# A change to a kernel

A Trainium2 kernel in raw Bass. Each change is traced through the code before it is run; then its result is given, and at the end why.

## The inputs

From the reference program:

~~~python
D_MODEL = 2048
BATCH = 1
SEQ = 256
DEPTH = 2
CHUNK = 64
D_MIX = D_MODEL
N_MIXERS = 4
GROUP_W = D_MIX // N_MIXERS
LRU_HEADS = 4
LRU_BLOCK = GROUP_W // LRU_HEADS
LRU_CONV = 4
LRU_C = 8.0
SCONV_W = 3
GLA_HEADS = 4
GLA_DK = GROUP_W // (2 * GLA_HEADS)
GLA_DV = GROUP_W // GLA_HEADS
GLA_RANK = 16
GLA_TAU = 16.0
ATT_HEADS = 4
ATT_HD = GROUP_W // ATT_HEADS
ATT_PREV_CHUNKS = 8
ATT_BAND = ATT_PREV_CHUNKS + 1
REL_CLIP = 256
N_GROUPS = 4
EXPERTS_PER_GROUP = 4
N_EXPERTS = N_GROUPS * EXPERTS_PER_GROUP
TOP_K = 2
D_EXPERT = D_MODEL // 4
LN_EPS = 1e-5
RMS_EPS = 1e-6
DN_ALPHA = (2 * DEPTH) ** 0.25
DN_BETA = (8 * DEPTH) ** -0.25
IN_SPLITS = (GROUP_W, GROUP_W,
             GROUP_W, GROUP_W, GROUP_W,
             GLA_HEADS * GLA_DK, GLA_HEADS * GLA_DK, GROUP_W, GROUP_W, GLA_RANK,
             GROUP_W, GROUP_W, GROUP_W)
D_IN = sum(IN_SPLITS)
SPLIT_POINTS = tuple(int(p) for p in np.cumsum(IN_SPLITS)[:-1])
~~~

The reference program's inputs, by name, type and shape:

~~~text
x: float32 [1, 256, 2048]
ln0_g: float32 [2048]
ln0_b: float32 [2048]
w_in: float32 [2, 2048, 5648]
conv_a_w: float32 [2, 4, 512]
conv_a_b: float32 [2, 512]
lru_wa: float32 [2, 4, 128, 128]
lru_ba: float32 [2, 512]
lru_wx: float32 [2, 4, 128, 128]
lru_bx: float32 [2, 512]
lru_lam: float32 [2, 512]
conv_b_w: float32 [2, 3, 512]
gla_wa2: float32 [2, 16, 256]
gla_ba2: float32 [2, 256]
gla_norm_w: float32 [2, 512]
att_rel_bias: float32 [2, 4, 513]
w_out: float32 [2, 2048, 2048]
ln1_g: float32 [2, 2048]
ln1_b: float32 [2, 2048]
w_rg: float32 [2, 2048, 4]
b_rg: float32 [2, 4]
w_re: float32 [2, 2048, 16]
b_re: float32 [2, 16]
w_gate: float32 [2, 16, 2048, 512]
w_up: float32 [2, 16, 2048, 512]
w_down: float32 [2, 16, 512, 2048]
ln2_g: float32 [2, 2048]
ln2_b: float32 [2, 2048]
~~~

## The kernel

This version passes the check below. Parts that the changes do not touch are left out, as marked.

~~~python
from contextlib import ExitStack
import itertools
import numpy as np
import concourse.bass as bass
from concourse import mybir
F32 = mybir.dt.float32
F32R = mybir.dt.float32r
I32 = mybir.dt.int32
U32 = mybir.dt.uint32
ALU = mybir.AluOpType
ACT = mybir.ActivationFunctionType
AX = mybir.AxisListType
P = 128
# ... lines 14 to 28 left out
        self.sem, self.per_layer = sem, per_layer
    def at(self, layer, k):
        return layer * self.per_layer + k
def trunk(nc, x, ln0_g, ln0_b, w_in, conv_a_w, conv_a_b, lru_wa, lru_ba, lru_wx, lru_bx, lru_lam, conv_b_w,
          gla_wa2, gla_ba2, gla_norm_w, att_rel_bias, w_out, ln1_g, ln1_b, w_rg, b_rg, w_re, b_re,
          w_gate, w_up, w_down, ln2_g, ln2_b, out):
    _, T, D = x.shape
    L, E = w_gate.shape[0], w_gate.shape[1]
    F = w_gate.shape[3]
    KD = D // P
    KF = F // P
    NT = T // P
    CH = 64
    HEADS = 4
    G = w_rg.shape[2]
    NR = G + E
    NB_MAX = 2 * T // BLK + E
    N_IN = len(W_IN)
    N_OUT = D // 512
    NQ = 4 * (N_IN + N_OUT)
# ... lines 49 to 57 left out
    LRU_C, TAU = 8.0, 16.0
    ctx = ExitStack()
    with ctx:
        def sb(name, shape, dt=F32):
            return ctx.enter_context(nc.sbuf_tensor(name, shape, dt))
        def semaphore(name):
            return ctx.enter_context(nc.semaphore(name))
        def signal(name, per_layer):
            return Signal(semaphore(name), per_layer)
# ... lines 67 to 74 left out
        def area(kib, words):
            return room[:, (96 + kib) * KB:(96 + kib) * KB + words]
# ... lines 77 to 92 left out
        c_aT, c_wa2 = area(52, T), area(53, 256)
        c_wca = area(54, KD * 32).rearrange("p (k r) -> p k r", k=KD)
        c_sq, b_p = unit(52), unit(52)
        a_PT = blocks(area(52, HEADS * 384), HEADS)
        c_bcum, c_t1 = area(56, 512), area(58, 512)
        c_rs, b_cv = unit(56), unit(56)
        c_qd, c_ki, c_ke = area(60, 512), area(62, 512), area(64, 512)
        r_g, a_H = unit(60), area(62, 1024)
        r_x, a_kT, b_h = unit(66), unit(66), unit(66)
        r_w = area(70, 1024).rearrange("p (m h j) -> p m h j", m=2, h=HEADS)
        r_d = unit(70)
        c_keT = area(74, 512).rearrange("p (t c) -> p t c", t=NT)
        c_scT = blocks(unit(76), 8)
        a_P = blocks(area(74, HEADS * 384), HEADS)
        c_v, c_g = unit(80), unit(80)
        c_state = area(84, 3 * 256).rearrange("p (n b v) -> p n b v", n=3, b=2)
        a_v = unit(84)
        mix_at = {8: (80, 84), 0: (70, 74), 12: (0, 4), 4: (8, 12)}
        mix_hi = {k: part(f"mix_hi_{k}", [P, 4, T], arena_at + a * 1024) for k, (a, _) in mix_at.items()}
        mix_lo = {k: part(f"mix_lo_{k}", [P, 4, T], arena_at + b * 1024) for k, (_, b) in mix_at.items()}
# ... lines 113 to 119 stand in the diff
        y_hi, y_lo = part("y_hi", [P, 512], arena_at + 48 * 1024), part("y_lo", [P, 512], arena_at + 52 * 1024)
        place = part("place", [P, T], arena_at + 50 * 1024)
        marked, weighed = (area(51, 4 * BLK)[:, i * NT * BLK:(i + 1) * NT * BLK].rearrange("p (t s) -> p t s", t=NT)
                           for i in range(2))
        slot_weight = area(51, 4 * BLK + 1)[:, 4 * BLK:4 * BLK + 1]
        wide = area(74, D)
        hmid, sgate, hmT = area(82, P), area(82, 2 * P)[:, P:2 * P], area(87, 2 * P)[:, P:2 * P]
# ... lines 127 to 139 stand in the diff
        limits = sb("limits", [P, T // BLK - 1])
        slot_of = sb("slot_of", [P, 1])
        stats = sb("stats", [P, NT, 4, 6])
        mv = sb("mv", [P, NT, 2])
        rstd = sb("rstd", [P, NT, 2])
        sums, mean_neg, eps_col = sb("sums", [P, NT, 5]), sb("mean_neg", [P, NT]), sb("eps_col", [P, 1])
        nmax, rsum = sb("nmax", [P, 2, HEADS]), sb("rsum", [P, 2, HEADS])
        blast = sb("blast", [P, 8])
        br = sb("br", [P, NR])
        def small(at, shape):
            n = int(np.prod(shape))
            ap = area(83, 512)[:, at:at + n]
# ... lines 152 to 160 left out
        lg, rank = early(320, (NT, 5, 4)), early(360, (NT, 5, 4))
# ... lines 162 to 174 left out
        norm_rows = sb("norm_rows", [P, 512])
# ... lines 176 to 178 left out
        ps = ctx.enter_context(nc.psum_tensor("ps", [P, 8, 512], F32))
        def banks(b, n):
            return ps[:, b:b + n, :].rearrange("p b n -> p (b n)")
# ... lines 182 to 194 left out
        par_loaded, lnc_loaded, lnc0_loaded = semaphore("par_loaded"), semaphore("lnc_loaded"), semaphore("lnc0_loaded")
# ... lines 196 to 198 left out
        router_loaded = signal("router_loaded", 16 * 4)
        lru_loaded = signal("lru_loaded", 16 * 2)
        gb_in_loaded = semaphore("gb_in_loaded")
        gb1_loaded = signal("gb1_loaded", 32)
# ... lines 203 to 207 left out
        sc_last, last_added, std_last = (
            signal("sc_last", 4 * NT), signal("last_added", 4 * NT), signal("std_last", NT))
        var_ready, std_ready = semaphore("var_ready"), semaphore("std_ready")
        xn_ready = [semaphore(f"xn_ready_{t}") for t in range(NT)]
        xnT_done, hT_act, hT_dve = (semaphore(n) for n in ("xnT_done", "hT_act", "hT_dve"))
        h_ready = semaphore("h_ready")
        hT_rounded, hT_split = signal("hT_rounded", 5), signal("hT_split", 5)
        z_evac = signal("z_evac", 2 * (N_IN - 1))
        out_first, res_add = signal("out_first", 1), signal("res_add", 2 * N_OUT)
        att_scores, att_max, att_exp, att_prob = (signal(n, 1) for n in ("att_scores", "att_max", "att_exp", "att_prob"))
        att_pT, att_pTs, att_o, att_done = (signal(n, 1) for n in ("att_pT", "att_pTs", "att_o", "att_done"))
        ca_done, ca_evac, la_done, la_abs, la_ln, bc_ready = (
            signal(n, 1) for n in ("ca_done", "ca_evac", "la_done", "la_abs", "la_ln", "bc_ready"))
        exps_ready, qk_ready, sc_zero = (signal(n, 1) for n in ("exps_ready", "qk_ready", "sc_zero"))
        ke_T, ke_evac, gsc_done, gsc_evac = (signal(n, 1) for n in ("ke_T", "ke_evac", "gsc_done", "gsc_evac"))
        kv_done, state_ready, go_done, sq_ready, ms_done, ms_sqrt, rs_done, gla_done = (
            signal(n, 1) for n in ("kv_done", "state_ready", "go_done", "sq_ready", "ms_done", "ms_sqrt", "rs_done",
                                   "gla_done"))
        u_ready, gates_done, gates_free, at_ready, om_ready, mult_ready, lru_done = (
            signal(n, 1) for n in ("u_ready", "gates_done", "gates_free", "at_ready", "om_ready", "mult_ready",
# ... lines 228 to 235 stand in the diff
            signal(n, 1) for n in ("logits_done", "ex_in", "ex_ready", "m_ready", "ranks_done", "tab_ready"))
        rows_zero, gain_spread, hk_ready = semaphore("rows_zero"), signal("gain_spread", 1), signal("hk_ready", NT)
        weighed_ready, place_done, y_rest = semaphore("weighed_ready"), semaphore("place_done"), semaphore("y_rest")
        tab_first = signal("tab_first", 1)
        first_hot, first_gathered, first_rows, first_turned = (
            signal(n, 1) for n in ("first_hot", "first_gathered", "first_rows", "first_turned"))
        hot_ready, xrow_done, xrow_ready, xT_done, xe_ready, gu_done, sg_ready, hm_ready, hmT_done, hmT_ready = (
            semaphore(n) for n in ("hot_ready", "xrow_done", "xrow_ready", "xT_done", "xe_ready", "gu_done",
                                   "sg_ready", "hm_ready", "hmT_done", "hmT_ready"))
        y_done, y_ready, place_ready, sc_done, added = (
            semaphore(n) for n in ("y_done", "y_ready", "place_ready", "sc_done", "added"))
# ... lines 247 to 253 left out
        def load_parameters(eng, l):
            for name, ap in (("conv_a_w", conv_a_w), ("conv_b_w", conv_b_w)):
                r0, n = ROWS[name]
                eng.dma_start(par_rows[l * NROWS + r0:l * NROWS + r0 + n, :],
                              ap[l].rearrange("k (b c) -> (k b) c", c=P)).then_inc(par_loaded, 16)
            for name, ap in (("conv_a_b", conv_a_b), ("lru_ba", lru_ba), ("lru_bx", lru_bx), ("lru_lam", lru_lam),
                             ("gla_ba2", gla_ba2), ("gla_norm_w", gla_norm_w)):
# ... lines 261 to 266 stand in the diff
                s, q = n // 4, n % 4
                if s < N_IN:
                    c0 = W_IN[s][1]
                    src = w_in[l, :, c0:c0 + 512].rearrange("(p k) n -> p k n", k=KD)[:, 4 * q:4 * q + 4, :]
# ... lines 271 to 276 left out
            def load_entry(l):
# ... lines 278 to 284 left out
                if l == 0:
                    for v in range(2 * L):
                        for m in range(2):
                            src = ((ln1_g, ln1_b), (ln2_g, ln2_b))[v % 2][m][v // 2]
                            eng.dma_start(lnc[:, v + 1, m, :], src.rearrange("(p k) -> p k", k=KD)).then_inc(lnc_loaded, 16)
# ... lines 290 to 303 left out
            def load_unit(l, u):
# ... lines 305 to 321 left out
                elif u == 3:
                    eng.wait_ge(w_used.sem, w_used.at(l, NQ - 4))
                elif u == 2:
                    eng.wait_ge(w_used.sem, w_used.at(l, NQ - 2))
                elif u == 7:
                    eng.wait_ge(w_used.sem, w_used.at(l, NQ))
# ... lines 328 to 345 left out
            for l in range(L):
                for m, w in enumerate((lru_wa, lru_wx)):
# ... lines 348 to 356 left out
                for i, v in enumerate((ln1_b, ln1_g)):
                    eng.dma_start(norm_rows[i:P:BLK, :], v[l].rearrange("(c n) -> c n", c=4)).then_inc(gb1_loaded.sem, 16)
                for n in range(18, 40):
                    load_quarter(l, n)
# ... lines 361 to 368 stand in the diff
                    load_quarter(l, n)
                    if n in AHEAD_OF:
# ... lines 371 to 373 left out
                if l + 1 < L:
# ... lines 375 to 378 left out
            eng.wait_ge(h_ready, NT * L + 1)
            eng.dma_start(out[0, 0:P, :], h[:, 0, :]).then_inc(stored, 16)
            for i in range(2):
                sl = slice(i * D // 2, (i + 1) * D // 2)
                eng.wait_ge(h_ready, NT * L + 2 + i)
                eng.dma_start(out[0, P:T, sl], h[:, 1, sl]).then_inc(stored, 16)
            eng.wait_ge(stored, 16 * 3)
        def var_count(n, t):
            return NT * ((n + 1) // 2) + t + 1
# ... lines 388 to 435 left out
        def _(eng):
            def round_w(l, n):
                if n >= 4:
                    eng.wait_ge(w_used.sem, w_used.at(l, n - 3))
                eng.wait_ge(w_loaded[n % UNITS], 16 * (l * (NQ // UNITS) + n // UNITS + 1))
                eng.activation(w_hi[n % 4][:], w_raw(n % UNITS), ACT.Copy).then_inc(w_rounded.sem, 1)
            def root(n, t):
                eng.wait_ge(var_ready, var_count(n, t))
                eng.activation(rstd[:, t, 0:1], rstd[:, t, 1:2], ACT.Sqrt).then_inc(std_ready, 1)
            def transposed(n, c, dst):
                eng.wait_ge(xnT_done, n // 2 * 8 + c + 1)
                for k in (2 * c, 2 * c + 1):
                    last = eng.activation(dst[:, k, :], ps[:, c, (k % 2) * T:(k % 2) * T + T], ACT.Identity,
                                          bias=lnc[:, n, 1, k:k + 1], scale=lnc[:, n, 0, k:k + 1])
                last.then_inc(hT_act, 1)
            def entry(l):
                def rounded(q, k0=0):
# ... lines 453 to 455 left out
                    eng.activation(hT_hi[:, k, :], hT[:, k, :], ACT.Copy).then_inc(hT_rounded.sem, 1)
# ... lines 457 to 474 left out
            for m, v in enumerate((ln0_g, ln0_b)):
                eng.dma_start(lnc[:, 0, m, :], v.rearrange("(p k) -> p k", k=KD)).then_inc(lnc0_loaded, 16)
# ... lines 477 to 483 left out
            for l in range(L):
                def rounds(first, end):
                    for n in range(first, end):
                        round_w(l, n)
# ... lines 488 to 495 left out
                eng.activation(c_aT, ps[:, 4, 0:T], ACT.Copy).then_inc(ca_evac.sem, 1)
# ... lines 497 to 501 left out
                eng.activation(c_t1, c_t1, ACT.Ln, bias=1.0).then_inc(la_ln.sem, 1)
# ... lines 503 to 511 left out
                eng.activation(blast[:], c_bcum.rearrange("p (n c) -> p n c", c=CH)[:, :, CH - 1], ACT.Exp,
                               scale=1.0 / TAU).then_inc(exps_ready.sem, 1)
# ... lines 514 to 517 left out
                eng.activation(c_keT.rearrange("p t c -> p (t c)"), ps[:, 6, :], ACT.Copy).then_inc(ke_evac.sem, 1)
# ... lines 519 to 538 left out
                for b in range(4):
                    last = eng.activation(r_r[:, b * T:b * T + T], r_r[:, b * T:b * T + T], ACT.Exp,
                                          scale=csn[:, l, b:b + 1])
# ... lines 542 to 549 left out
                eng.activation(c_sq, banks(4, 2), ACT.Square).then_inc(sq_ready.sem, 1)
# ... lines 551 to 569 left out
                eng.activation(a_PT, ps[:, 4:8, 0:384], ACT.Copy).then_inc(att_pTs.sem, 1)
                rounds(34, 36)
# ... lines 572 to 574 left out
                eng.activation(mixT[:, 12:16, :].rearrange("p k t -> p (k t)"), banks(4, 2), ACT.Copy
                               ).then_inc(att_done.sem, 1)
                rounds(36, 39)
                def round_mix(k):
                    eng.activation(mix_hi[k][:], mixT[:, k:k + 4, :], ACT.Copy).then_inc(mix_rounded.sem, 1)
                round_mix(8)
                evacuate(8, b_c)
                rounds(39, 41)
                eng.wait_ge(lru_done.sem, lru_done.at(l, 1))
                round_mix(0)
                rounds(41, 43)
                evacuate(9, b_h)
                rounds(43, 47)
                eng.wait_ge(w_used.sem, w_used.at(l, 4 * N_IN))
# ... lines 589 to 614 stand in the diff
                def copy_of(done, count, dst, b, ready):
                    eng.wait_ge(done, count)
                    eng.activation(dst, ps[:, b, 0:dst.shape[1]], ACT.Copy).then_inc(ready, 1)
                copy_of(first_gathered.sem, first_gathered.at(l, 1), xrow, 3, first_rows.sem)
                eng.wait_ge(tab_first.sem, tab_first.at(l, 1))
                g0, nb = expert_row(eng, 1, 0), expert_row(eng, 4, 0)
                with eng.Fori(0, nb) as j:
# ... lines 622 to 627 left out
                    eng.activation(place[:], ps[:, 1, P:P + T], ACT.Copy).then_inc(place_ready, 1)
                    eng.activation(slot_weight, ps[:, 1, P + T:P + T + 1], ACT.Copy)
                    eng.drain()
                    eng.wait_ge(y_done, g + 1)
                    eng.activation(y_hi[:], ps[:, 2, :], ACT.Identity, scale=slot_weight).then_inc(y_ready, 1)
                eng.activation(sums[:, 0, 4:5], eps_col[:], ACT.Sqrt)
                if l + 1 < L:
                    round_w(l + 1, 0)
                for t in range(NT):
                    eng.wait_ge(last_added.sem, last_added.at(l, 4 * t + 4))
                    eng.activation(xrow[:, 0:4], sums[:, t, 0:4], ACT.Copy, scale=-1.0 / D, accum_out=mean_neg[:, t:t + 1])
                    eng.drain()
                    eng.activation(wide, h[:, t, :], ACT.Square, bias=mean_neg[:, t:t + 1], accum_out=sums[:, t, 4:5])
                    eng.drain()
                    eng.activation(rstd[:, t, 0:1], sums[:, t, 4:5], ACT.Sqrt, bias=eps_col[:], scale=1.0 / D
                                   ).then_inc(std_last.sem, 1)
                if l + 1 < L:
                    round_w(l + 1, 1)
                if l + 1 < L:
                    entry(l + 1)
        @block.tensor
        def _(eng):
            def turn(n, early):
                def part(c, t):
                    for k in (2 * c, 2 * c + 1):
# ... lines 653 to 662 stand in the diff
                    part(c, 1).then_inc(xnT_done, 1)
            def keep_busy(n, bank):
                for _ in range(n):
                    eng.matmul(ps[:, bank, 0:P], ones[:], ident[:], start=True, stop=True)
            def after_turn(n):
                eng.wait_ge(hT_act, 2 * n + 1)
                keep_busy(6, 0)
            eng.wait_ge(consts, 1)
            keep_busy(28, 0)
            turn(0, range(8))
            after_turn(0)
            for l in range(L):
                def project(s, first, end, between=None):
# ... lines 676 to 678 left out
                    for q in range(first, end):
# ... lines 680 to 682 left out
                        for ks, o in itertools.product(parts, range(2 if name in TOKEN_MAJOR else 4)):
                            if s == 0 and o == 0:
                                eng.wait_ge(hT_split.sem, hT_split.at(l, q + 2 if q else ks[0] // 2 + 1))
                            for k in ks:
                                kk = 4 * q + k
                                hi, lo = w_hi[n % 4][:, k, :], w_lo[n % UNITS][:, k, :]
                                for j, (x_, w_) in enumerate(((hT_hi, hi), (hT_hi, lo), (hT_lo, hi))):
                                    opens, ends = kk == 0 and j == 0, kk == KD - 1 and j == 2
# ... lines 691 to 697 left out
                            if between and (q, o) in between:
                                between[q, o]()
# ... lines 700 to 706 stand in the diff
                for k in range(KD):
                    c = 32 * (k % 4)
                    last = eng.matmul(ps[c:c + 32, 4, 0:T], c_wca[:, k, :], hT[:, k, :], start=(k < 4), stop=(k >= KD - 4),
                                      tile_position=(0, c))
# ... lines 711 to 719 left out
                for b in range(2):
                    for t in range(NT):
                        last = eng.transpose(ps[:, 6, t * 256 + b * P:t * 256 + b * P + P],
                                             c_ke[:, b * T + t * P:b * T + t * P + P], ident[:])
# ... lines 724 to 793 left out
                for hd in range(HEADS):
                    for c in range(3):
                        last = eng.transpose(ps[:, 4 + hd, c * P:c * P + P], a_P[:, hd, c * P:c * P + P], ident[:])
# ... lines 797 to 804 left out
                    last = eng.matmul(o[:, P:T], v[:, 1, hd * P:hd * P + P], a_PT[:, hd, T:384], start=False, stop=True)
                last.then_inc(att_o.sem, 1)
# ... lines 807 to 831 stand in the diff
                    if c == 0:
                        eng.wait_ge(z_evac.sem, z_evac.at(l, 2 * (N_IN - 1)))
                    elif c >= 2:
                        eng.wait_ge(res_add.sem, res_add.at(l, 2 * (c - 2) + 2))
                    def half(q, t):
# ... lines 837 to 839 left out
                        for k in range(4):
                            hi, lo = w_hi[n % 4][:, k, :], w_lo[n % UNITS][:, k, :]
                            for j, (m, w) in enumerate(((mix_hi[k0], hi), (mix_hi[k0], lo), (mix_lo[k0], hi))):
# ... lines 843 to 845 left out
                    if c < N_OUT - 1:
                        for q in range(4):
                            if c == 0:
                                eng.wait_ge(mix_split.sem, mix_split.at(l, q + 1))
                            elif c == 1 and q == 0:
# ... lines 851 to 871 stand in the diff
                                      start=True, stop=True)
                eng.wait_ge(gb1_loaded.sem, gb1_loaded.at(l, 32))
                for c in (2, 3, 0):
                    spread_gain(c)
                eng.wait_ge(m_ready.sem, m_ready.at(l, 1))
                eng.matmul(ps[:, 1, 0:32], before[:], M[:, 2], start=True, stop=False)
# ... lines 878 to 884 stand in the diff
                        for c in range(4):
                            r0 = BLK * c
                            last = eng.matmul(ps[r0:r0 + BLK, 3, :], hot[:, t, :],
                                              h_k[:, t, 4 * c:4 * c + 4, :],
                                              start=(t == 0), stop=(t == NT - 1), tile_position=(0, r0))
                    last.then_inc(done, 1)
                def turn_rows(ready, count, done):
                    eng.wait_ge(ready, count)
                    for q in range(4):
                        last = eng.transpose(ps[:, 3, q * P:q * P + P], xrow[:, q * P:q * P + P], ident[:])
                    last.then_inc(done, 1)
                def scatter_rows(bank, c, t):
                    r0 = BLK * c
                    for i, y in enumerate((y_hi, y_lo)):
                        last = eng.matmul(ps[:, bank, :], place[r0:r0 + BLK, t * P:t * P + P], y[r0:r0 + BLK, :],
                                          start=(i == 0), stop=(i == 1), tile_position=(r0, 0))
# ... lines 901 to 922 left out
                def expert_block(g, first_unit):
# ... lines 924 to 943 left out
                    eng.transpose(ps[:, 1, 0:P], hmid, ident[:]).then_inc(hmT_done, 1)
                    turn_rows(xrow_ready, g + 1, xT_done)
                    eng.wait_ge(hmT_ready, g + 1)
                    for f in range(KF):
# ... lines 948 to 950 left out
                        for c in range(4):
                            r0 = BLK * c
                            last = eng.matmul(ps[r0:r0 + BLK, 2, :], hmT[:, BLK * f:BLK * f + BLK],
                                              unit_down(u)[:, f % 2, c * 512:c * 512 + 512],
                                              start=(f == 0), stop=(f == KF - 1), tile_position=(0, r0))
                        if f == 1:
                            last.then_inc(y_half, 1)
                            scatter(g, 1)
                            place_block(g)
# ... lines 960 to 968 stand in the diff
                    n, g1 = expert_row(eng, 0, e), expert_row(eng, 1, e)
                    with eng.Fori(0, n) as j:
# ... lines 971 to 979 left out
                if l + 1 < L:
                    eng.wait_ge(last_added.sem, last_added.at(l, 4 * NT))
                    keep_busy(4, 0)
# ... lines 983 to 985 left out
        def _(eng):
            def tt(o, a, b, op):
                return eng.tensor_tensor(o, a, b, op)
            def ts(o, a, s1, s2, op0, op1=None):
                return eng.tensor_scalar(o, a, s1, s2, op0, op1) if op1 is not None else eng.tensor_scalar(o, a, s1, None, op0)
# ... lines 991 to 994 left out
            def variance(t, eps):
# ... lines 996 to 998 left out
                ts(rstd[:, t, 1:2], mv[:, t, 1:2], eps, None, ALU.add).then_inc(var_ready, 1)
            def normalize(n, t):
                eng.wait_ge(std_ready, var_count(n, t))
                eng.reciprocal(rstd[:, t, 1:2], rstd[:, t, 0:1])
                eng.drain()
                ts(h[:, t, :], h[:, t, :], mv[:, t, 0:1], rstd[:, t, 1:2], ALU.subtract, ALU.mult).then_inc(xn_ready[t], 1)
# ... lines 1005 to 1010 left out
            def entry(l):
                def rest(q, k0=0):
                    eng.wait_ge(hT_rounded.sem, hT_rounded.at(l, q + 2 if q else k0 // 2 + 1))
                    k = slice(4 * q + k0, 4 * q + (4 if q else k0 + 2))
                    tt(hT_lo[:, k, :], hT[:, k, :], hT_hi[:, k, :].bitcast(F32), ALU.subtract).then_inc(hT_split.sem, 1)
# ... lines 1016 to 1046 left out
            def softplus():
# ... lines 1048 to 1058 left out
                for d in (13.0, 11.0, 9.0, 7.0, 5.0, 3.0, 1.0):
# ... lines 1060 to 1062 left out
                    ts(s3, s3, 1.0 / d, None, ALU.add)
# ... lines 1064 to 1068 left out
                ts(cs[:], s3, LRU_C, None, ALU.mult)
                ts(csn[:], s3, -LRU_C, None, ALU.mult).then_inc(cs_ready, 1)
            eng.wait_ge(consts, 1)
            eng.tensor_reduce(fold[:], ident[:].rearrange("p (c n) -> p n c", c=4), AX.X, ALU.add).then_inc(fold_ready, 1)
            eng.drain()
            tt(t32[:, 0].rearrange("p t e -> p (t e)"), fold[:], iota[:], ALU.mult)
            eng.drain()
            eng.tensor_reduce(slot_of[:], t32[:, 0].rearrange("p t e -> p (t e)"), AX.X, ALU.add)
            for l in range(L):
                def splits(first, end):
                    for n in range(first, end):
                        split_w(l, n)
                def column(name, i):
                    return par[:, l, ROWS[name][0] + i:ROWS[name][0] + i + 1]
# ... lines 1083 to 1088 stand in the diff
                    eng.wait_ge(par_ready, 1)
                    lam = par[:, :, ROWS["lru_lam"][0]:ROWS["lru_lam"][0] + 4]
                    ts(sp[:, 0, :].rearrange("p (l b) -> p l b", l=L), lam, -1.0, 0.0, ALU.mult, ALU.max)
                    eng.scalar_tensor_tensor(sp[:, 1, :].rearrange("p (l b) -> p l b", l=L), lam, -1.0, lam, ALU.mult, ALU.min
# ... lines 1093 to 1095 left out
                for b in range(2):
                    ts(c_bcum[:, b * T:b * T + T], ps[:, 5, b * T:b * T + T], column("gla_ba2", b), None, ALU.add)
# ... lines 1098 to 1101 left out
                eng.scalar_tensor_tensor(c_t1, c_bcum, 0.0, c_t1, ALU.min, ALU.subtract)
# ... lines 1103 to 1108 left out
                tt(c_t1.rearrange("p (n c) -> p n c", c=CH), bc3[:, :, CH - 1:CH].to_broadcast([P, 8, CH]), bc3,
                   ALU.subtract).then_inc(bc_ready.sem, 1)
# ... lines 1111 to 1182 left out
                tt(c_rs, c_rs, banks(4, 2), ALU.mult).then_inc(rs_done.sem, 1)
# ... lines 1184 to 1199 left out
                eng.tensor_reduce(nmax[:, 1, :], a_P[:, :, P:384], AX.X, ALU.max, negate=True).then_inc(att_max.sem, 1)
# ... lines 1201 to 1243 left out
                def residual(c, t):
                    sl = h[:, t, c * 512:c * 512 + 512]
                    eng.scalar_tensor_tensor(sl, sl, ALPHA, ps[:, 2 * ((N_IN + c) % 2) + t, :], ALU.mult, ALU.add
                                             ).then_inc(res_add.sem, 1)
                    eng.drain()
                    eng.bn_stats(stats[:, t, c, :], sl)
                for c in range(N_OUT - 1):
                    splits(49 + 4 * c, min(51 + 4 * c, NQ))
                    eng.wait_ge(w_used.sem, w_used.at(l, 4 * (N_IN + c) + 4))
                    residual(c, 0)
                    splits(51 + 4 * c, min(52 + 4 * c, NQ))
                    residual(c, 1)
                    splits(52 + 4 * c, min(53 + 4 * c, NQ))
                    if c == 0:
# ... lines 1258 to 1288 stand in the diff
                others = rows4.rearrange("p r (o j) -> p r o j", o=1).to_broadcast(pairs)
                own = rows4.rearrange("p r (i o) -> p r i o", o=1).to_broadcast(pairs)
# ... lines 1291 to 1294 left out
                tt(equal_, equal_, below[:].rearrange("p (o i) j -> p o i j", o=1).to_broadcast(pairs), ALU.mult)
# ... lines 1296 to 1298 left out
                eng.tensor_reduce(rank.rearrange("p t r i -> p (t r) i"), above_, AX.X, ALU.add)
                eng.drain()
                ts(sel[:, :, 0, :], rank[:, :, 0, :], 0.0, None, ALU.is_equal)
                eng.drain()
                group = sel[:, :, 0, :].rearrange("p t (g o) -> p t g o", o=1).to_broadcast([P, NT, G, 4])
                picks = [M[:, i].rearrange("p t (g e) -> p t g e", g=G) for i in range(3)]
# ... lines 1305 to 1314 left out
                eng.tensor_reduce(ex[:, :, 4:5], gap.rearrange("p t g e -> p t (g e)"), AX.X, ALU.add).then_inc(ex_in.sem, 1)
# ... lines 1316 to 1320 left out
                tt(hot, hot, M[:, 2, :, 0:1].to_broadcast([P, NT, BLK]), ALU.mult).then_inc(first_hot.sem, 1)
                tt(over, ps[:, 1, 32:48].rearrange("p (e o) -> p e o", o=1).to_broadcast([P, 16, T // BLK - 1]),
                   limits[:].rearrange("p (o n) -> p o n", o=1).to_broadcast([P, 16, T // BLK - 1]), ALU.is_gt)
                eng.drain()
                eng.tensor_reduce(tab[:, 0, :], over, AX.X, ALU.add)
                eng.drain()
                eng.scalar_tensor_tensor(key, tab[:, 0, :], 16.0, first_key[:], ALU.mult, ALU.add)
                ts(tab[:, 0, :], tab[:, 0, :], 1.0, None, ALU.add)
                eng.drain()
                eng.tensor_reduce(total[:, 0, :], tab[:, 0, :], AX.X, ALU.add)
# ... lines 1331 to 1337 left out
                eng.scalar_tensor_tensor(tabi[:, 5, 0:1], total[:, 0, :], 1.0, carry[:], ALU.subtract, ALU.add
                                         ).then_inc(tab_first.sem, 1)
                tt(sorted_by, key.rearrange("p (o n) -> p o n", o=1).to_broadcast([P, 16, 16]),
# ... lines 1341 to 1350 stand in the diff
                    x4 = xe.rearrange("p (q c s) -> p q c s", q=4, c=4)
                    eng.wait_ge(done, count)
                    tt(x4, ps[:, 3, :].rearrange("p (q c s) -> p q c s", q=4, c=4), g_, ALU.mult)
# ... lines 1354 to 1359 stand in the diff
                ts(block_iota, iota[:], float(BLK), None, ALU.add)
                eng.tensor_copy(place_iota, iota[:])
                eng.drain()
                tt(t32, M[:, 0:2], pos.rearrange("p (o t) e -> p o t e", o=1).to_broadcast([P, 2, NT, 16]), ALU.mult)
                ts(tab[:, 1, :], tab[:, 1, :], carry[:], None, ALU.add)
                eng.drain()
                eng.tensor_reduce(pos12, t32, AX.X, ALU.add)
                eng.drain()
                def slots(iota_):
                    return tt(hot_2, iota_.rearrange("p (o u s) -> p o u s", o=1, u=1).to_broadcast([P, 2, NT, BLK]),
                              pos12.to_broadcast([P, 2, NT, BLK]), ALU.is_equal)
                def mark():
# ... lines 1372 to 1374 left out
                    ts(block_iota, block_iota, float(BLK), None, ALU.add)
# ... lines 1376 to 1392 left out
                eng.tensor_reduce(gval, ex[:, :, 0:4], AX.X, ALU.add)
                ts(wts[:, 1], ex[:, :, 4:5], 1.0, None, ALU.add)
# ... lines 1395 to 1397 left out
                eng.reciprocal(wts[:, 0], gval)
# ... lines 1399 to 1406 left out
                    eng.wait_ge(sg_ready, g + 1)
                    tt(hmid, sgate, ps[:, 0, P:2 * P], ALU.mult).then_inc(hm_ready, 1)
# ... lines 1409 to 1415 stand in the diff
                tt(carry[:], carry[:], total[:, 0, :], ALU.add)
                eng.tensor_reduce(expert_at, sorted_by, AX.X, ALU.add)
                eng.tensor_copy(tab[:, 2, :], iota[:, 0:16])
                eng.drain()
                tt(sorted_by, expert_at.rearrange("p (o n) -> p o n", o=1).to_broadcast([P, 16, 16]),
                   iota[:, 0:16].rearrange("p (e o) -> p e o", o=1).to_broadcast([P, 16, 16]), ALU.is_equal)
                eng.drain()
                hidden(g0)
                for r0, r1 in ((0, 2), (2, 3)):
                    n = r1 - r0
                    tt(table_by[:, 0:n], tab[:, r0:r1].rearrange("p r (o e) -> p r o e", o=1).to_broadcast([P, n, 16, 16]),
                       sorted_by.rearrange("p (o n) e -> p o n e", o=1).to_broadcast([P, n, 16, 16]), ALU.mult)
                    eng.drain()
                    eng.tensor_reduce(tabf[:, r0:r1], table_by[:, 0:n], AX.X, ALU.add)
# ... lines 1430 to 1453 left out
                if l + 1 < L:
                    for t in range(NT):
# ... lines 1456 to 1458 left out
                        ts(h[:, t, :], h[:, t, :], mean_neg[:, t:t + 1], rstd[:, t, 1:2], ALU.add, ALU.mult
                           ).then_inc(xn_ready[t], 1)
# ... lines 1461 to 1467 left out
            eng.wait_ge(gb_in_loaded, 32 * (L + 1))
            for t in range(NT):
                eng.wait_ge(std_last.sem, std_last.at(L - 1, t + 1))
# ... lines 1471 to 1495 left out
~~~

## The check

Each version is built for the chip and then run in the instruction-level simulator with its race detector on. The run must end, and the outputs must be finite and agree with the reference within bounds. A version can fail by a data race, a semaphore race, a deadlock, NaN or inf, wrong values, a read of memory that it has not written, or a refusal by the build. The simulator fills memory that was never written with NaN and refuses most reads of bytes that still belong to an earlier tile.

## Change 1, to the kernel above

~~~diff
--- before.py
+++ after.py
@@ -113,7 +113,7 @@
         wr = area(64, KD * 32).rearrange("p (k n) -> p k n", k=KD)
         hT_r = area(48, KD * T).rearrange("p (k t) -> p k t", k=KD)
         wb = area(66, KD * 32).rearrange("p (k n) -> p k n", k=KD)
-        wb_sum = area(68, 32)
+        wb_sum, wr_sum = area(68, 64)[:, 0:32], area(68, 64)[:, 32:64]
         lgp = area(82, T)
         h_k = area(66, NT * D).rearrange("p (t k q) -> p t k q", t=NT, k=KD)
         xrow, xe = area(64, 512), area(85, 512)
@@ -127,13 +127,15 @@
         hot = area(87, NT * BLK).rearrange("p (t s) -> p t s", t=NT)
         block_iota = area(87, 3 * BLK)[:, 2 * BLK:3 * BLK]
         place_iota = area(87, 4 * BLK)[:, 3 * BLK:4 * BLK]
-        par_rows = area(60, P)
+        par_rows, lnr_rows = area(60, 2 * P)[:, 0:P], area(60, 2 * P)[:, P:2 * P]
         ident, ones, before = sb("ident", [P, P]), sb("ones", [P, P]), sb("before", [P, P])
         causal = sb("causal", [P, P])
         par = sb("par", [P, L, NROWS])
         cs, csn = sb("cs", [P, L, 4]), sb("csn", [P, L, 4])
         sp = sb("sp", [P, 4, L * 4])
         lnc = sb("lnc", [P, 1 + 2 * L, 2, KD])
+        lnr = sb("lnr", [P, L, 2, KD])
+        minus_sum = sb("minus_sum", [P, NR])
         fold = sb("fold", [P, 32])
         below = sb("below", [P, 4, 4])
         iota = sb("iota", [P, BLK])
@@ -228,8 +230,10 @@
                                    "lru_done"))
         mixb_ready = signal("mixb_ready", 2)
         mix_rounded, mix_split = signal("mix_rounded", 4), signal("mix_split", 4)
-        lgp_done, lgp_ready = signal("lgp_done", NT), signal("lgp_ready", NT)
-        half_turned, hr_act, hr_dve = signal("half_turned", 4 * NT), signal("hr_act", 6), signal("hr_dve", 2)
+        lgp_done, lgp_ready = signal("lgp_done", 1), signal("lgp_ready", 1)
+        chunk_turned, chunk_kept, last_kept = (
+            signal("chunk_turned", 4 * NT), signal("chunk_kept", 4 * NT - 1), signal("last_kept", 1))
+        norm_known = signal("norm_known", NT)
         wr_ready, wb_done = signal("wr_ready", 1), signal("wb_done", 1)
         fold_ready = semaphore("fold_ready")
         logits_done, ex_in, ex_ready, m_ready, ranks_done, tab_ready = (
@@ -261,6 +265,9 @@
                 r0, n = ROWS[name]
                 eng.dma_start(par_rows[l * NROWS + r0:l * NROWS + r0 + n, :],
                               ap[l].rearrange("(b c) -> b c", c=P)).then_inc(par_loaded, 16)
+            for m, ap in enumerate((ln1_g, ln1_b)):
+                eng.dma_start(lnr_rows[(2 * l + m) * KD:(2 * l + m + 1) * KD, :],
+                              ap[l].rearrange("(k c) -> k c", c=P)).then_inc(par_loaded, 16)
         @block.sync
         def _(eng):
             def load_quarter(l, n):
@@ -361,8 +368,8 @@
                     if n in AHEAD_OF:
                         load_unit(l, AHEAD_OF[n])
                 eng.wait_ge(att_pT.sem, att_pT.at(l, 1))
-                eng.dma_start(wr[:, :, 0:G], w_rg[l].rearrange("(p k) g -> p k g", k=KD)).then_inc(router_loaded.sem, 16)
-                eng.dma_start(wr[:, :, G:NR], w_re[l].rearrange("(p k) g -> p k g", k=KD)).then_inc(router_loaded.sem, 16)
+                eng.dma_start(wr[:, :, 0:G], w_rg[l].rearrange("(k p) g -> p k g", k=KD)).then_inc(router_loaded.sem, 16)
+                eng.dma_start(wr[:, :, G:NR], w_re[l].rearrange("(k p) g -> p k g", k=KD)).then_inc(router_loaded.sem, 16)
                 eng.dma_start(br[:, 0:G], b_rg[l:l + 1].to_broadcast([P, G])).then_inc(router_loaded.sem, 16)
                 eng.dma_start(br[:, G:NR], b_re[l:l + 1].to_broadcast([P, E])).then_inc(router_loaded.sem, 16)
                 for n in range(40, NQ):
@@ -589,26 +596,25 @@
                 round_mix(12)
                 eng.wait_ge(mixb_ready.sem, mixb_ready.at(l, 2))
                 round_mix(4)
-                rounds(47, NQ)
-                def half_evac(t, b):
-                    eng.wait_ge(half_turned.sem, half_turned.at(l, 4 * t + b + 1))
-                    eng.activation(hT_r[:, 4 * b:4 * b + 4, t * P:t * P + P], ps[:, 4 - 4 * t + b, :], ACT.Copy
-                                   ).then_inc(hr_act.sem, 1)
-                def logits_evac(t):
-                    eng.wait_ge(lgp_done.sem, lgp_done.at(l, t + 1))
-                    eng.activation(lgp[:, t * P:t * P + P], ps[:, 4, t * P:t * P + P], ACT.Copy).then_inc(lgp_ready.sem, 1)
+                def keep_chunk(c, t):
+                    eng.wait_ge(chunk_turned.sem, chunk_turned.at(l, 2 * c + t + 1))
+                    eng.activation(hT_r[:, 4 * c:4 * c + 4, t * P:t * P + P], ps[:, 6 + t, :], ACT.Copy
+                                   ).then_inc(chunk_kept.sem, 1)
+                rounds(47, 54)
+                for c in range(N_OUT - 1):
+                    for t in range(NT):
+                        keep_chunk(c, t)
+                    rounds(54 + 4 * c, min(58 + 4 * c, NQ))
                 def by_features(t):
-                    eng.activation(h_k[:, t], h[:, t, :].rearrange("a (p k) -> a k p", k=KD), ACT.Copy
-                                   ).then_inc(hk_ready.sem, 1)
+                    eng.wait_ge(norm_known.sem, norm_known.at(l, t + 1))
+                    eng.activation(h_k[:, t], h[:, t, :].rearrange("a (p k) -> a k p", k=KD), ACT.Identity,
+                                   bias=mean_neg[:, t:t + 1], scale=rstd[:, t, 1:2]).then_inc(hk_ready.sem, 1)
                 root(2 * l + 1, 0)
-                for b in range(4):
-                    half_evac(0, b)
+                keep_chunk(N_OUT - 1, 0)
                 by_features(0)
-                logits_evac(0)
+                eng.wait_ge(lgp_done.sem, lgp_done.at(l, 1))
+                eng.activation(lgp, ps[:, 4, 0:T], ACT.Copy).then_inc(lgp_ready.sem, 1)
                 root(2 * l + 1, 1)
-                for b in range(0, 4, 2):
-                    half_evac(1, b)
-                logits_evac(1)
                 by_features(1)
                 eng.wait_ge(ex_in.sem, ex_in.at(l, 1))
                 eng.activation(ex, ex, ACT.Exp).then_inc(ex_ready.sem, 1)
@@ -653,10 +659,10 @@
                         o = (k % 2) * T + t * P
                         last = eng.transpose(ps[:, c, o:o + P], h[:, t, k:D:KD], ident[:])
                     return last
-                eng.wait_ge(xn_ready[0], n + 1)
+                eng.wait_ge(xn_ready[0], n // 2 + 1)
                 for c in early:
                     part(c, 0)
-                eng.wait_ge(xn_ready[1], n + 1)
+                eng.wait_ge(xn_ready[1], n // 2 + 1)
                 for c in range(8):
                     if c not in early:
                         part(c, 0)
@@ -700,7 +706,8 @@
                         last.then_inc(w_used.sem, 1)
                 project(0, 0, 4)
                 if l == 0:
-                    eng.wait_ge(par_loaded, 16 * 8 * L)
+                    eng.wait_ge(par_loaded, 16 * 10 * L)
+                    eng.transpose(ps[:, 6, P:P + 2 * L * KD], lnr_rows[0:2 * L * KD, :], ident[0:2 * L * KD, 0:2 * L * KD])
                     eng.transpose(ps[:, 6, 0:L * NROWS], par_rows[0:L * NROWS, :], ident[0:L * NROWS, 0:L * NROWS]
                                   ).then_inc(par_T, 1)
                 eng.wait_ge(small_loaded.sem, small_loaded.at(l, 80))
@@ -807,25 +814,23 @@
                 project(8, 2, 4)
                 project(9, 0, 4)
                 project(10, 0, 4)
-                def turn_half(t):
-                    eng.wait_ge(xn_ready[t], 2 * l + 2)
-                    for b in range(4):
-                        for k in range(4):
-                            last = eng.transpose(ps[:, 4 - 4 * t + b, k * P:k * P + P], h[:, t, 4 * b + k:D:KD], ident[:])
-                        last.then_inc(half_turned.sem, 1)
-                def router(t):
-                    eng.wait_ge(hr_act.sem, hr_act.at(l, 4 + 2 * t))
-                    if t:
-                        eng.wait_ge(hr_dve.sem, hr_dve.at(l, 2))
-                    for k in range(KD):
-                        c = 32 * (k % 4)
-                        last = eng.matmul(ps[c:c + 32, 4, t * P:t * P + P], wr[:, k, :], hT_r[:, k, t * P:t * P + P],
-                                          start=(k < 4), stop=(k >= KD - 4), tile_position=(0, c))
-                    last.then_inc(lgp_done.sem, 1)
-                    keep_busy(4, 7)
-                    eng.wait_ge(lgp_ready.sem, lgp_ready.at(l, t + 1))
-                    return eng.matmul(ps[:, 5, t * NR:t * NR + NR], lgp[:, t * P:t * P + P], fold[:, 0:NR],
-                                      start=True, stop=True)
+                def turn_chunk(c, t):
+                    eng.wait_ge(res_add.sem, res_add.at(l, 2 * c + t + 1))
+                    if c:
+                        eng.wait_ge(chunk_kept.sem, chunk_kept.at(l, 2 * c + t - 1))
+                    for k in range(4):
+                        last = eng.transpose(ps[:, 6 + t, k * P:k * P + P], h[:, t, (4 * c + k) * P:(4 * c + k + 1) * P], ident[:])
+                    last.then_inc(chunk_turned.sem, 1)
+                def router_part(c, t):
+                    if (c, t) == (N_OUT - 1, 1):
+                        eng.wait_ge(last_kept.sem, last_kept.at(l, 1))
+                    else:
+                        eng.wait_ge(chunk_kept.sem, chunk_kept.at(l, 2 * c + t + 1))
+                    for k in range(4):
+                        last = eng.matmul(ps[32 * k:32 * k + 32, 4, t * P:t * P + P], wr[:, 4 * c + k, :],
+                                          hT_r[:, 4 * c + k, t * P:t * P + P], start=(c == 0 and t == 0), stop=(c == N_OUT - 1 and t == 1),
+                                          tile_position=(0, 32 * k))
+                    return last
                 for c in range(N_OUT):
                     s = N_IN + c
                     b = 2 * (s % 2)
@@ -851,21 +856,42 @@
                                 eng.wait_ge(mixb_ready.sem, mixb_ready.at(l, 2))
                             half(q, 0)
                             half(q, 1).then_inc(w_used.sem, 1)
+                            if c and q == 1:
+                                for t in range(NT):
+                                    turn_chunk(c - 1, t)
+                            elif c and q == 3:
+                                if c == 1:
+                                    eng.wait_ge(wr_ready.sem, wr_ready.at(l, 1))
+                                for t in range(NT):
+                                    router_part(c - 1, t)
                     else:
                         for q in range(4):
                             last = half(q, 0)
+                            if q == 1:
+                                for t in range(NT):
+                                    turn_chunk(c - 1, t)
                         last.then_inc(out_first.sem, 1)
                         for q in range(4):
-                            if q == 3:
-                                turn_half(0)
+                            if q == 1:
+                                for t in range(NT):
+                                    router_part(c - 1, t)
+                            elif q == 3:
+                                turn_chunk(c, 0)
                             half(q, 1).then_inc(w_used.sem, 1)
                     if c == 1:
-                        eng.wait_ge(wr_ready.sem, wr_ready.at(l, 1))
-                        eng.matmul(ps[:, 7, 0:NR], ones[:], wb_sum[:, 0:NR], start=True, stop=True).then_inc(wb_done.sem, 1)
+                        eng.matmul(ps[:, 5, 0:64], ones[:], area(68, 64), start=True, stop=True).then_inc(wb_done.sem, 1)
                 eng.wait_ge(fold_ready, 1)
-                router(0)
-                turn_half(1)
-                router(1).then_inc(logits_done.sem, 1)
+                router_part(N_OUT - 1, 0)
+                keep_busy(2, 2)
+                turn_chunk(N_OUT - 1, 1)
+                keep_busy(4, 2)
+                router_part(N_OUT - 1, 1).then_inc(lgp_done.sem, 1)
+                keep_busy(2, 2)
+                eng.wait_ge(lgp_ready.sem, lgp_ready.at(l, 1))
+                for t in range(NT):
+                    last = eng.matmul(ps[:, 5, t * NR:t * NR + NR], lgp[:, t * P:t * P + P], fold[:, 0:NR],
+                                      start=True, stop=True)
+                last.then_inc(logits_done.sem, 1)
                 def spread_gain(c):
                     r0 = BLK * c
                     return eng.matmul(ps[:, 4 + c, :], ident[:, r0 + 1:r0 + 2].to_broadcast([P, P]), norm_rows[:],
@@ -878,7 +904,6 @@
                 eng.matmul(ps[:, 1, 16:32], ones[:], M[:, 2, 0, :], start=False, stop=False)
                 eng.matmul(ps[:, 1, 32:48], ones[:], M[:, 2, 0, :], start=False, stop=False)
                 eng.matmul(ps[:, 1, 32:48], ones[:], M[:, 2, 1, :], start=False, stop=True).then_inc(ranks_done.sem, 1)
-                spread_gain(1).then_inc(gain_spread.sem, 1)
                 def gather(ready, count, done):
                     eng.wait_ge(ready, count)
                     for t in range(NT):
@@ -960,9 +985,11 @@
                     last.then_inc(y_done, 1)
                 eng.wait_ge(hk_ready.sem, hk_ready.at(l, NT))
                 gather(first_hot.sem, first_hot.at(l, 1), first_gathered.sem)
+                spread_gain(1).then_inc(gain_spread.sem, 1)
+                turn_rows(first_rows.sem, first_rows.at(l, 1), first_turned.sem)
+                keep_busy(3, 2)
                 eng.wait_ge(tab_first.sem, tab_first.at(l, 1))
                 g0, nb = expert_row(eng, 1, 0), expert_row(eng, 4, 0)
-                turn_rows(first_rows.sem, first_rows.at(l, 1), first_turned.sem)
                 for e in range(E):
                     if e == FIXED:
                         eng.wait_ge(tab_ready.sem, tab_ready.at(l, 1))
@@ -1083,6 +1110,7 @@
                 splits(AHEAD, 7)
                 if l == 0:
                     eng.wait_ge(par_T, 1)
+                    eng.tensor_copy(lnr[:].rearrange("p l m k -> p (l m k)"), ps[:, 6, P:P + 2 * L * KD])
                     eng.tensor_copy(par[:].rearrange("p l r -> p (l r)"), ps[:, 6, 0:L * NROWS]).then_inc(par_ready, 1)
                 splits(7, 8)
                 if l == 0:
@@ -1258,31 +1286,43 @@
                         eng.wait_ge(router_loaded.sem, router_loaded.at(l, 64))
                         if l == 0:
                             eng.wait_ge(lnc_loaded, 16 * 4 * L)
-                        gain, shift_ = (lnc[:, 2 * l + 1, i, :].rearrange("p (k o) -> p k o", o=1).to_broadcast([P, KD, 32])
+                        gain, shift_ = (lnr[:, l, i, :].rearrange("p (k o) -> p k o", o=1).to_broadcast([P, KD, 32])
                                         for i in range(2))
                         tt(wb, wr, shift_, ALU.mult)
                         eng.drain()
                         tt(wr, wr, gain, ALU.mult)
+                        eng.drain()
+                        eng.tensor_reduce(wr_sum, wr.rearrange("p k n -> p n k"), AX.X, ALU.add)
                         eng.tensor_reduce(wb_sum, wb.rearrange("p k n -> p n k"), AX.X, ALU.add).then_inc(wr_ready.sem, 1)
                     elif c == 2:
                         eng.wait_ge(wb_done.sem, wb_done.at(l, 1))
-                        tt(br[:], br[:], ps[:, 7, 0:NR], ALU.add)
+                        tt(br[:], br[:], ps[:, 5, 0:NR], ALU.add)
+                        ts(minus_sum[:], ps[:, 5, 32:32 + NR], -1.0, None, ALU.mult)
                 eng.wait_ge(out_first.sem, out_first.at(l, 1))
                 residual(N_OUT - 1, 0)
                 variance(0, LN_EPS)
-                normalize(2 * l + 1, 0)
+                def know(t):
+                    eng.wait_ge(std_ready, var_count(2 * l + 1, t))
+                    eng.reciprocal(rstd[:, t, 1:2], rstd[:, t, 0:1])
+                    eng.drain()
+                    ts(mean_neg[:, t:t + 1], mv[:, t, 0:1], rstd[:, t, 1:2], -1.0, ALU.mult, ALU.mult
+                       ).then_inc(norm_known.sem, 1)
+                know(0)
                 eng.wait_ge(w_used.sem, w_used.at(l, NQ))
                 residual(N_OUT - 1, 1)
+                eng.wait_ge(chunk_turned.sem, chunk_turned.at(l, 4 * NT))
+                eng.tensor_copy(hT_r[:, 12:16, P:T], ps[:, 7, :].rearrange("p (k t) -> p k t", k=4)
+                                ).then_inc(last_kept.sem, 1)
                 variance(1, LN_EPS)
-                normalize(2 * l + 1, 1)
-                for b in range(1, 4, 2):
-                    eng.wait_ge(half_turned.sem, half_turned.at(l, 4 + b + 1))
-                    eng.tensor_copy(hT_r[:, 4 * b:4 * b + 4, P:T], ps[:, b, :].rearrange("p (k t) -> p k t", k=4)
-                                    ).then_inc(hr_dve.sem, 1)
-                eng.wait_ge(lgp_done.sem, lgp_done.at(l, NT))
+                know(1)
                 eng.wait_ge(logits_done.sem, logits_done.at(l, 1))
-                tt(lg.rearrange("p t r e -> p t (r e)"), ps[:, 5, 0:NT * NR].rearrange("p (t n) -> p t n", t=NT),
-                   br[:].rearrange("p (o n) -> p o n", o=1).to_broadcast([P, NT, NR]), ALU.add)
+                flat = lg.rearrange("p t r e -> p t (r e)")
+                for t in range(NT):
+                    eng.scalar_tensor_tensor(flat[:, t, :], minus_sum[:], mv[:, t, 0:1], ps[:, 5, t * NR:t * NR + NR],
+                                             ALU.mult, ALU.add)
+                eng.drain()
+                for t in range(NT):
+                    eng.scalar_tensor_tensor(flat[:, t, :], flat[:, t, :], rstd[:, t, 1:2], br[:], ALU.mult, ALU.add)
                 eng.drain()
                 pairs = [P, NT * 5, 4, 4]
                 rows4 = lg.rearrange("p t r e -> p (t r) e")
@@ -1341,10 +1381,6 @@
                    key.rearrange("p (e o) -> p e o", o=1).to_broadcast([P, 16, 16]), ALU.is_gt)
                 eng.drain()
                 tt(sorted_blocks, sorted_by, tab[:, 0:1, :].to_broadcast([P, 16, 16]), ALU.mult)
-                eng.wait_ge(gb1_loaded.sem, gb1_loaded.at(l, 32))
-                eng.tensor_copy(y_hi[:], norm_rows[:])
-                eng.drain()
-                tt(y_lo[:], norm_rows[:], y_hi[:].bitcast(F32), ALU.subtract)
                 def take_rows(done, count):
                     g_, b_ = (lnc[:, 2 * l + 1, i, :].rearrange("p (c q o) -> p q c o", q=4, o=1).to_broadcast([P, 4, 4, BLK])
                               for i in range(2))
@@ -1354,6 +1390,10 @@
                     eng.drain()
                     tt(x4, x4, b_, ALU.add).then_inc(xe_ready, 1)
                 take_rows(first_turned.sem, first_turned.at(l, 1))
+                eng.wait_ge(gb1_loaded.sem, gb1_loaded.at(l, 32))
+                eng.tensor_copy(y_hi[:], norm_rows[:])
+                eng.drain()
+                tt(y_lo[:], norm_rows[:], y_hi[:].bitcast(F32), ALU.subtract)
                 eng.tensor_reduce(tab[:, 1, :], sorted_blocks, AX.X, ALU.add)
                 eng.drain()
                 eng.scalar_tensor_tensor(pos, tab[:, 1:2, :].to_broadcast([P, NT, 16]), float(BLK), counts, ALU.mult, ALU.add)
@@ -1409,7 +1449,10 @@
                 eng.wait_ge(gain_spread.sem, gain_spread.at(l, 1))
                 eng.wait_ge(hk_ready.sem, hk_ready.at(l, NT))
                 for t in range(NT):
-                    tt(h[:, t, :], h[:, t, :], banks(4, 4), ALU.mult)
+                    eng.scalar_tensor_tensor(h[:, t, :], h[:, t, :], mv[:, t, 0:1], banks(4, 4), ALU.subtract, ALU.mult)
+                eng.drain()
+                for t in range(NT):
+                    ts(h[:, t, :], h[:, t, :], rstd[:, t, 1:2], None, ALU.mult)
                 ts(place[:], slot_of[:].to_broadcast([P, T]), 0.0, None, ALU.is_equal).then_inc(place_ready, 1)
                 eng.wait_ge(tab_first.sem, tab_first.at(l, 1))
                 g0, nb = expert_row(eng, 1, 0), expert_row(eng, 4, 0)
~~~

### Trace

1. Hunks in order.
   - `wr_sum` joins `wb_sum` in `area(68, 64)`.
   - `lnr_rows` is the second 128 words of `area(60, 2 * P)`; new tensors `lnr` (256 bytes per partition) and `minus_sum` [P, NR].
   - Signals `half_turned`, `hr_act`, `hr_dve` go; `chunk_turned` (8 per layer), `chunk_kept` (7), `last_kept`, `norm_known` (2) come; `lgp_done` and `lgp_ready` shrink to 1.
   - Two more parameter DMAs per layer; router weights load as `(k p)`.
   - ScalarE: `keep_chunk` between rounds; `by_features` normalizes.
   - TensorE: `xn_ready` counts use `n // 2 + 1`; one more parameter transpose into bank 6; `turn_chunk` (banks 6, 7) and `router_part` (bank 4) run inside the output projection; the sums go to bank 5; `spread_gain(1)` and `turn_rows` move.
   - VectorE: `lnr` copy, `wr_sum`, `minus_sum`, `know`, late logits correction, later `y_hi`/`y_lo`, LN1 applied to `h` later.

2. Parameter path. `load_parameters` issues 2 + 6 + 2 = 10 DMAs per layer, and TensorE waits for `16 * 10 * L`. Rows `(2 * l + m) * KD` run 0 to 63 for L = 2, KD = 16, all loaded before the 64-row transpose. Its output is columns 128 to 191 of bank 6; `par_rows` has 128 rows, so the other transpose stays below column 128. `par_T` sits on the second one, and the Trainium skill's TensorE page says matmuls complete in program order, so both are done. VectorE copies both after `par_T`. `lnr_rows` lies inside `r_g`'s unit, beside `par_rows`; `c_qd` at the same place belongs to later work. Other uses of those bytes at start-up are in lines left out.

3. Does the new feature order agree? `turn_chunk` transposes columns `(4c+k)*P` to `+P`, so `hT_r[:, j]` holds feature `j*128 + p`. `wr` is now `(k p)` and `lnr` is the transpose of `(k c)` rows. The three agree. `h_k` keeps the old order with `lnc`, and `gather` and `take_rows` keep it also.

4. Could the weight pipeline deadlock with `keep_chunk` in it? `project(10)` is the last input projection, so N_IN = 11, N_OUT = 4, NQ = 60; the output projection uses n = 44 + 4c + q.
   - `rounds(47, 54)`: n = 53 waits for `w_used` 50, which TensorE gives at c = 1, q = 1, before `turn_chunk(0, ·)`.
   - `turn_chunk(0, 1)` waits for `res_add` 2; VectorE needs splits up to 51, already rounded, and `w_used` 48. Met.
   - VectorE's split 52 needs round 52 (`w_used` 49), then it gives `wr_ready`, which TensorE awaits at c = 1, q = 3. Splits 50 and 51 are done by then.
   - `router_part(0, ·)` waits for `chunk_kept` 1 and 2, given after round 53. Met.
   - Middle: `rounds(54, 58)`: 57 waits for `w_used` 54 (c = 2, q = 1). VectorE `residual(1, ·)` needs rounds 54 and 55, `w_used` 51 and 52. `turn_chunk(1, ·)` follows.
   - `rounds(58, 60)`: 59 waits for 56, the end of c = 2, whose weights 52 to 55 are split. For c = 2 the range is 62 to 60, empty. `residual(2, ·)` then runs, and `turn_chunk(2, ·)` at c = 3 gets `res_add` 5, 6.
   No cycle.

5. Tail. TensorE's `turn_chunk(3, 0)` waits for `res_add` 7, after `out_first`. ScalarE's `root(…, 0)` needs `var_ready` from `variance(0)`, which VectorE issues before `know(0)`. `router_part(3, 0)` gets `chunk_kept` 7. VectorE waits for `w_used` 60, gives `res_add` 8, waits for `chunk_turned` 8, gives `last_kept`; `router_part(3, 1)` then gives `lgp_done`. ScalarE's second `root` stands after the `lgp` copy, and `variance(1)` after `last_kept`. No wait points backward.

6. PSUM reuse of banks 6 and 7. `turn_chunk(c, t)` waits for `chunk_kept` 2c + t − 1, which is chunk (c−1, t) in the same bank; for (3, 1) it is 6, chunk (2, 1). Chunk (3, 1) alone is read by VectorE, guarded by `chunk_turned` 8. The later `spread_gain(2)` and `(3)` follow `chunk_kept` 7 and `last_kept` on TensorE. For c = 0, bank contents of attention were taken by `att_pTs` before the `att_o` products.

7. Bank 4 accumulation: does one `start` suffice for two column halves? At c = 0, t = 0 the four matmuls, one per 32-partition quadrant, clear the bits of the whole bank in each quadrant. The t = 1 matmul finds clear bits and overwrites; later ones add. The PSUM page allows `first_mm` only on the first matmul issued there with disjoint columns, which is exactly this. Projections use banks 0 to 3, sums bank 5, fillers bank 2, so nobody clears bank 4 midway. The earlier contents (banks 4, 5) were read by ScalarE for `att_done`, ahead of `round_mix(12)` and the `mix_split` counts that c = 0 awaits.

8. Banks 5 and 2. The sums matmul follows `wr_ready`, whose increment is on the `wb_sum` reduction after the `wr_sum` one. VectorE reads bank 5 under `wb_done`; the next write, the logits, follows `lgp_ready`, hence `last_kept`, hence those reads. `keep_busy(2, 2)` follows `chunk_kept` 7, hence `res_add` 7, after `residual(2, 1)`; c = 3 uses banks 0 and 1.

9. SBUF: `hT_r` (48 to 64) is now written from c = 1 instead of the end. Is a mixer buffer still live there? `b_p`, `b_cv`, `r_g`, `c_sq`, `a_PT`, `a_H` serve the mixers; ScalarE has already waited for `lru_done`, `mixb_ready` 2 and written the attention output. `mix_hi`/`mix_lo` sit at 0–16, 70–78 and 80–88, outside it. `h_k` (66 to 82) overlays `wb`, the sums, `mix_hi[0]`, `mix_lo[0]` and part of `mix_hi[8]`; `by_features(0)` follows `chunk_turned` 7, issued after the sums matmul and after t = 1 trips q = 0 to 2. The q-to-k0 order is left out; the mixes at 70 and 74 precede index 4 in rounding order, and index 4 lies at 8 to 16.

10. Arithmetic. `know` sets `mean_neg` = −mean·rstd after a drain, so `by_features` gives h·rstd − mean·rstd. Logits: (S − mean·sum(wr))·rstd + br, with `minus_sum` negated, a drain between the two passes, and one PSUM input each. The pointer scalars are SBUF [P, 1]. `br` already contains the shift sum. For `h`: (h − mean)·gain, drain, ·rstd; `hk_ready` for both tokens is awaited before this overwrite.

11. Counts on `xn_ready`. `know` no longer increments it. Increments are one from the first normalization and one at a layer's end; `turn(0)` needs 1 and `turn(2)` needs 2. `var_count` is unchanged: 3 and 4 in layer 0, 5 and 6 in layer 1.

12. Moved work. `gather` waits for `first_hot`, `spread_gain(1)` writes bank 5 after `m_ready`, and `turn_rows` waits for `first_rows`, which ScalarE gives after `first_gathered`. VectorE gives `tab_first` before `take_rows`. `y_hi` at 48 overwrites `hT_r` long after `logits_done`, and precedes `place_ready`. The reload of `norm_rows` for the next layer is in left-out lines.

13. Semaphores grow by one. Growth in SBUF is about 340 bytes; the total cannot be formed.

14. The riskiest new access is the early write of `hT_r` over mixer space, closed by `eng.wait_ge(mixb_ready.sem, mixb_ready.at(l, 2))` together with the earlier `lru_done` wait. No fault appears in the printed lines; residual risk lies in left-out layouts and router rounding. The forecast is a pass.

Verdict before the run: it passes the check (chance of passing: 82 in 100).

### Result

The version passed the check. It also gave the right result on a Trainium2 chip.

## Why change 1 passed

A near version failed with a data race:

~~~text
RaceCondition: Single-core race (core 0)
READ(h) without proper synchronization with prior op WRITE(h) which is DVE instruction #304, but this READ is only synchronized with DVE instructions through #302.
Prior Instruction I-15308 : DVE TensorScalarPtr wait:S[hk_ready]>=2 out=[dt.float32@h_set:[[4096, 128], [1, 2048]]] in=[dt.float32@h_set:[[4096, 128], [1, 2048]], dt.float32@mv_set:[[4, 128], [1, 1]], dt.float32@ps_set+2048:[[4096, 128], [1, 2048]]] op0=AluOpType.subtract reverse0=False op1=AluOpType.mult reverse1=False apply_transpose=False is_tensor_scalar_addr=False is_scalar_tensor_tensor=True is_tensor_tensor_scan=False negate_second_output=False 
[cut]
~~~

From that version to this one:

~~~diff
--- before.py
+++ after.py
@@ -1451,4 +1451,5 @@
                 for t in range(NT):
                     eng.scalar_tensor_tensor(h[:, t, :], h[:, t, :], mv[:, t, 0:1], banks(4, 4), ALU.subtract, ALU.mult)
+                eng.drain()
                 for t in range(NT):
                     ts(h[:, t, :], h[:, t, :], rstd[:, t, 1:2], None, ALU.mult)
~~~

The new two-pass update of `h` is where it could most easily break. VectorE first writes each half of `h` with `eng.scalar_tensor_tensor(h[:, t, :], ..., ALU.subtract, ALU.mult)`, then reads it back with `ts(h[:, t, :], h[:, t, :], rstd[:, t, 1:2], None, ALU.mult)`. The old code had one `tt` per half and no read-back here. The `eng.drain()` between the loops orders the pair.

The near version lacks only that line. Its message names a READ(h) against `DVE instruction #304`, synchronized only through `#302`. The prior write waits for `hk_ready` and has `subtract` and `mult` with `mv` and `ps` inputs: the first loop's write, and its printed pattern fits `t = 0`. The reader is cut off; likely it is the `ts` for `t = 0`.

The message and the one-line repair together point to the rule: queue order on VectorE does not synchronize a read after a write. The Trainium skill's VectorE page agrees that the automatic flush after each op is no visibility fence; its PSUM page says a drain instruction waits until the engine is fully idle. The VectorE page also says one intervening DVE op removed the stale reads it measured. The `t = 1` write intervenes here, so the near version's harm on a chip stays unclear (no chip run of it is shown).

The trace in hindsight. The forecast was right. Step 10 decided it: "(h − mean)·gain, drain, ·rstd" names the line whose removal races, though the trace treated it briefly and ranked the early `hT_r` write as riskier. No step's conclusion is false, but two clauses are. Step 10's "one PSUM input each" holds only for the first logits pass; the second names no `ps` operand. Step 12 places the reload of `norm_rows` in left-out lines, but its DMA, `eng.dma_start(norm_rows[i:P:BLK, :], ...)`, is printed inside `for l in range(L)`; only what guards it is left out. Recounted: NQ 60, the `w_used` waits 50, 54 and 56, `res_add` 5 to 8, `chunk_kept` 6 and 7, and 336 bytes of growth all hold.

Step 9 rested on the left-out order of mix indices; steps 2, 6 and 12 touched left-out uses of the start-up bytes and of banks 6 and 7, and the left-out guard on the `norm_rows` reload. The pass settles these for the simulator, and the chip run gave the right result.

To carry over. When one VectorE op on a buffer is split into a write pass and a read-back pass in raw Bass, check for an explicit drain or a semaphore wait between the passes; queue order does not supply it.
